# A change to a kernel

A Trainium2 kernel in raw Bass. Each change is traced through the code before it is run; then its result is given, and at the end why.

## The inputs

From the reference program:

~~~python
D_MODEL = 1024
BATCH = 1
SEQ = 1024
DEPTH = 1
GRID_W = 64
CTX_LEN = 256
LN_EPS = 1e-5
DEEPNORM_ALPHA = (2.0 * DEPTH) ** 0.25
DEEPNORM_BETA = (8.0 * DEPTH) ** -0.25
SSD_EXPAND = 2
D_INNER = SSD_EXPAND * D_MODEL
SSD_HEAD_DIM = 64
SSD_HEADS = D_INNER // SSD_HEAD_DIM
SSD_GROUPS = 4
SSD_STATE = 128
SSD_CHUNK = 128
CONV_W = 5
CONV_CH = D_INNER + 2 * SSD_GROUPS * SSD_STATE
ATTN_HEAD_DIM = 64
ATTN_Q_HEADS = 16
ATTN_KV_HEADS = 4
GQA_GROUP = ATTN_Q_HEADS // ATTN_KV_HEADS
ATTN_WIDTH = ATTN_Q_HEADS * ATTN_HEAD_DIM
KV_WIDTH = ATTN_KV_HEADS * ATTN_HEAD_DIM
WINDOW = 128
ATTN_BLOCK = 128
ATTN_SCALE = ATTN_HEAD_DIM ** -0.5
ROPE_BASE = 10000.0
ROPE_AXIS_DIM = ATTN_HEAD_DIM // 2
N_IN = D_INNER + CONV_CH + 2 * SSD_HEADS + ATTN_WIDTH + 2 * KV_WIDTH + 2 * D_MODEL
N_EXPERTS = 16
EXPERT_FF = 1024
CAPACITY_FACTOR = 2
kernel_name = "hybrid_ssd_swa_ecmoe_dit_block"
~~~

The reference program's inputs, by name, type and shape:

~~~text
x: float32 [1, 1024, 1024]
c: float32 [1, 1024]
ctx: float32 [1, 256, 1024]
c_ctx: float32 [1024]
w_ada: float32 [1, 1024, 6144]
b_ada: float32 [1, 6144]
w_in: float32 [1, 1024, 8768]
conv_w: float32 [1, 5, 3072]
conv_b: float32 [1, 3072]
a_log: float32 [1, 2, 32]
dt_bias: float32 [1, 2, 32]
d_skip: float32 [1, 32]
ssd_norm_w: float32 [1, 2048]
attn_sink: float32 [1, 16]
w_ssd_br: float32 [1, 2048, 1024]
w_attn_br: float32 [1, 1024, 1024]
w_o: float32 [1, 1024, 1024]
b_o: float32 [1, 1024]
ln1_g: float32 [1, 1024]
ln1_b: float32 [1, 1024]
w_router: float32 [1, 1024, 16]
w_gate_up: float32 [1, 16, 1024, 2048]
w_down: float32 [1, 16, 1024, 1024]
ln2_g: float32 [1, 1024]
ln2_b: float32 [1, 1024]
~~~

## The kernel

This version passes the check below. Parts that the changes do not touch are left out, as marked.

~~~python
from contextlib import ExitStack
import numpy as np
import concourse.bass as bass
from concourse import mybir
ALU = mybir.AluOpType
ACT = mybir.ActivationFunctionType
AX_X = mybir.AxisListType.X
F32 = mybir.dt.float32
F32R = mybir.dt.float32r
U32 = mybir.dt.uint32
ds = bass.ds
P = 128
D = 1024
KT = D // P
SEQ = 1024
CTX = 256
TOK = CTX + SEQ
NCHUNK = TOK // P
CCHUNK = CTX // P
LCHUNK = SEQ // P
D_INNER = 2048
GROUPS = 4
STATE = 128
CONV_W = 5
CONV_CH = D_INNER + 2 * GROUPS * STATE
HEADS = 32
HPG = HEADS // GROUPS
PDIM = 64
QH = 16
KVH = 4
HD = 64
GRID_W = 64
WINDOW = 128
FF = 1024
EXPERTS = 16
CAP = 2 * SEQ // EXPERTS
EPS = 1e-5
# ... lines 38 to 41 left out
XBC0 = Z0 + D_INNER
DT0 = XBC0 + CONV_CH
Q0 = DT0 + 2 * HEADS
K0 = Q0 + QH * HD
V0 = K0 + KVH * HD
G0 = V0 + KVH * HD
BLANK = WINDOW
KV_LAT0 = CTX + BLANK
KV_TOK = KV_LAT0 + SEQ + BLANK
def shape_constants():
    i = np.arange(P)
    upper = (i[:, None] <= i[None, :]).astype(np.float32)
    inv = 10000.0 ** (-np.arange(0, HD // 2, 2, dtype=np.float32) / (HD // 2))
    t = np.arange(SEQ)
    row = (t // GRID_W).astype(np.float32)[:, None] * inv[None, :]
    col = (t % GRID_W).astype(np.float32)[:, None] * inv[None, :]
# ... lines 58 to 80 left out
class Stage:
    def __init__(self, nc, inputs, out, ctx):
        self.nc, self.x, self.out, self.ctx = nc, inputs, out, ctx
        self.sems = []
        self.credits, self.credit_lines = 0, self.scratch("credit_lines", [P, P])
    def sem(self, name):
        self.sems.append(self.nc.alloc_semaphore(name=name))
        return self.sems[-1]
# ... lines 89 to 92 left out
    def credit(self, pool, sems):
        for sem in sems:
            line = self.credits
            self.credits += 1
            pool.dma_start(self.credit_lines[line:line + 1, :], self.squares[line:line + 1, 0:P]).then_inc(sem, 16)
    def scratch(self, name, shape):
        return self.nc.dram_tensor(name, shape, F32).ap()
def own(stack, nc, name, shape, dtype=F32):
# ... lines 101 to 324 stand in the diff
    PAD = 2 + CTX + 4 + SEQ + 2
    W_OUT = PAD - 4
    with ExitStack() as st:
        squares = own(st, nc, "squares", [P, 5, P])
        cos, sin = own(st, nc, "cos", [P, SEQ]), own(st, nc, "sin", [P, SEQ])
        taps = own(st, nc, "conv_taps", [P, NX, CONV_W + 1])
# ... lines 331 to 335 left out
        wide = own(st, nc, "f_out", [P, 2, TOK])
        zeros = own(st, nc, "f_zeros", [P, BLANK])
# ... lines 338 to 343 stand in the diff
        ident, rotate = squares[:, 0, :], squares[:, 4, :]
        tables_in = s.sem("f_tables_in")
        w_in = [s.sem(f"f_w_in{b}") for b in range(2)]
        hi_made, w_free = s.sem("f_hi_made"), s.sem("f_w_free")
        used, acc_free = s.sem("f_w_used"), s.sem("f_acc_free")
# ... lines 349 to 354 stand in the diff
        wide_out = [s.sem(f"f_wide_out{b}") for b in range(2)]
        turned_out = [s.sem(f"f_turned_out{b}") for b in range(2)]
        zeros_made, blanks_out = s.sem("f_zeros_made"), s.sem("f_blanks_out")
# ... lines 358 to 363 stand in the diff
            with eng.Fori(0, n // 2) as i:
                for b in range(2):
                    step(2 * i + (f0 + b), b, kind, i + f0 // 2, 2 * i + (w0 + b))
        with nc.Block() as block:
            @block.sync
            def _(sp):
                sp.dma_start(squares[:], s.squares.rearrange("p (a q) -> p a q", q=P)[:, 0:5, :]).then_inc(tables_in, 16)
# ... lines 371 to 381 stand in the diff
                pe.wait_ge(tables_in, 64)
                def product(f, b, ctx, after_turn=False):
                    pe.wait_ge(w_free, f + 3)
                    pe.wait_ge(acc_free, f + 1)
                    if after_turn:
                        pe.wait_ge(ctx_turned, f + 1)
                    outs = [(cxt[:, b, 0:CTX], 0, CTX)] if ctx else []
# ... lines 389 to 396 left out
                def turn(f, b):
                    pe.wait_ge(wide_made, f + 3)
                    pe.wait_ge(tp_free, f + 1)
                    for c in range(NCHUNK):
                        at = cxt[:, b, CTX + c * P:CTX + c * P + P] if c < CCHUNK else tp[:, (c - CCHUNK) * P:(c - CCHUNK) * P + P]
                        mm = nc.tensor.transpose(at, wide[:, b, c * P:c * P + P], ident)
                    mm.then_inc(tp_full, 1)
# ... lines 404 to 422 left out
                with pe.Fori(1, NQ // 2) as i:
                    product(2 * i + NX, 0, False)
                    rotated(2 * i + (NX - 1), 1)
                    product(2 * i + (NX + 1), 1, False)
                    rotated(2 * i + NX, 0)
                for f in range(NX + NQ, NX + NQK, 2):
                    product(f, 0, True)
                    rotated(f - 1, 1)
                    product(f + 1, 1, True)
                    rotated(f, 0)
# ... lines 433 to 443 stand in the diff
                act.sem_inc(ctx_turned, 2)
                def split_hi(f, b, turn):
                    act.wait_ge(w_in[b], 16 * turn + 16)
                    act.wait_ge(used, f + 1)
                    nc.scalar.copy(whi[:, b], w[:, b]).then_inc(hi_made, 1)
                def turned_copy(f, b, turn):
                    act.wait_ge(tp_full, f + 1)
                    act.wait_ge(turned_out[b], 16 * turn + 16)
                    nc.scalar.copy(turned[:, b, 0:CTX], cxt[:, b, CTX:2 * CTX]).then_inc(ctx_turned, 1)
                    nc.scalar.copy(turned[:, b, CTX:TOK], tp[:]).then_inc(tp_free, 1)
                def evacuate(f, b, kind, turn, within):
                    act.wait_ge(used, f + 3)
                    if kind == "xbc":
# ... lines 457 to 464 left out
                        nc.scalar.activation(wide[:, b, CTX:TOK], conv[:, b, 4 + CTX:W_OUT], ACT.Silu,
                                             bias=tap[:, b, CONV_W:CS]).then_inc(wide_made, 1)
# ... lines 467 to 507 left out
            def _(dve):
# ... lines 509 to 511 left out
                def split_lo(f, b):
                    dve.wait_ge(hi_made, f + 1)
                    nc.vector.tensor_tensor(wlo[:, b], w[:, b], whi[:, b].bitcast(F32), ALU.subtract).then_inc(w_free, 1)
                def convolve(f, b, kind, turn, within):
                    split_lo(f + 1, 1 - b)
                    dve.wait_ge(wide_made, f + 1)
                    cut = slice(f, f + 1) if isinstance(f, int) else ds(f, 1)
# ... lines 519 to 539 left out
                split_lo(NX + 2, 0)
                rotate_in(NX, 0, 0)
                def keep_lo(n):
                    b, a = n % 2, CTX if n < NQ else 0
                    dve.wait_ge(qk_hi_made, n + 1)
                    nc.vector.tensor_tensor(qlo[:, b, a:TOK], wide[:, b, a:TOK], qhi[:, b, a:TOK].bitcast(F32),
                                            ALU.subtract).then_inc(qk_lo_made, 1)
                for n in range(1, NQK):
                    split_lo(NX + n + 2, n % 2)
# ... lines 549 to 557 stand in the diff
                pool.memset(zeros[:], 0.0).then_inc(zeros_made, 1)
                pool.wait_ge(zeros_made, 1)
                for part in (qkH, qkL):
                    for a in (CTX, KV_LAT0 + SEQ):
                        pool.dma_start(part[QH * HD:, a:a + BLANK].rearrange("(f p) t -> p f t", p=P),
                                       zeros[:].unsqueeze(1).to_broadcast([P, NQK - NQ, BLANK])).then_inc(blanks_out, 16)
                def store(f, b, kind, turn, within):
                    row = within * P
# ... lines 566 to 575 left out
                def store_split(n):
                    b, rows = n % 2, slice(n * P, n * P + P)
                    pool.wait_ge(qk_lo_made, n + 1)
                    for part, kept in ((qkH, qhi), (qkL, qlo)):
                        pool.dma_start(part[rows, KV_LAT0:KV_LAT0 + SEQ], kept[:, b, CTX:TOK].bitcast(F32)).then_inc(qk_out[b], 16)
                        if n >= NQ:
                            pool.dma_start(part[rows, 0:CTX], kept[:, b, 0:CTX].bitcast(F32)).then_inc(qk_out[b], 16)
                pairs(pool, "xbc", store)
                for n in range(NQK):
                    store_split(n)
                pairs(pool, "gate", store)
# ... lines 587 to 592 stand in the diff
                    pool.wait_ge(turned_out[b], 16 * NX // 2 + 16)
def project_t_stage(s, hi, lo, zT, vT, dtT):
# ... lines 595 to 597 left out
    with ExitStack() as st:
# ... lines 599 to 603 left out
        acc = bank(st, nc, "t_acc", [P, 8, 512])
        w_in = [s.sem(f"t_w_in{b}") for b in range(2)]
        hi_made, w_free = s.sem("t_hi_made"), s.sem("t_w_free")
        acc_full, acc_free = s.sem("t_acc_full"), s.sem("t_acc_free")
        rows_out = [s.sem(f"t_rows_out{j}") for j in range(STAGED)]
        zeros_made, zeros_out = s.sem("t_zeros_made"), s.sem("t_zeros_out")
        wv = s.x["w_in"][0].rearrange("(k p) n -> p k n", p=P)
        with nc.Block() as block:
            @block.sync
            def _(sp):
                with sp.Fori(0, NZ // 2) as i:
                    for b in range(2):
                        sp.wait_ge(w_free, 2 * i + (b + 1))
                        sp.dma_start(w[:, b], wv[:, :, ds(1024 * i + (Z0 + 512 * b), 512)]).then_inc(w_in[b], 16)
                sp.wait_ge(w_free, NZ + 1)
                sp.dma_start(w[:, 0, :, 0:VW], wv[:, :, V0:V0 + VW]).then_inc(w_in[0], 16)
                sp.dma_start(w[:, 0, :, VW:VW + DW], wv[:, :, DT0:DT0 + DW]).then_inc(w_in[0], 16)
            @block.tensor
            def _(pe):
                def product(u, b, tiles, t0, width):
# ... lines 624 to 645 left out
                def tile(n, j, turn, func, width, t):
                    act.wait_ge(acc_full, n + 1)
                    act.wait_ge(rows_out[j], 16 * turn)
                    nc.scalar.activation(rows[:, j, 0:width], acc[:, t % 8, 0:width], func).then_inc(acc_free, 1)
# ... lines 650 to 667 left out
            def _(dve):
                dve.sem_inc(w_free, 2)
                def split_lo(u, b, width):
                    dve.wait_ge(hi_made, u + 1)
                    nc.vector.tensor_tensor(wlo[:, b, :, 0:width], w[:, b, :, 0:width],
                                            whi[:, b, :, 0:width].bitcast(F32), ALU.subtract).then_inc(w_free, 1)
# ... lines 674 to 699 left out
def decay_stage(s, dtT, tabs, cumrow, logrow):
    nc = s.nc
    W = 2 * HEADS
    CUM, ECUM, DT, WX, DEC = range(5)
# ... lines 704 to 708 left out
        bias, alog = own(st, nc, "d_bias", [P, W]), own(st, nc, "d_alog", [P, W])
# ... lines 710 to 719 left out
        loaded, step, act_done = s.sem("d_loaded"), s.sem("d_step"), s.sem("d_act_done")
        sums_done, rows_done, copied, stored = s.sem("d_sums_done"), s.sem("d_rows_done"), s.sem("d_copied"), s.sem("d_stored")
# ... lines 722 to 744 left out
                def then(ins):
                    nonlocal done
                    done += 1
                    ins.then_inc(step, 1)
                    dve.wait_ge(step, done)
# ... lines 750 to 832 left out
        add = bank(st, nc, "s_add", [P, 2, D_INNER])
# ... lines 834 to 842 left out
            def _(sp):
                first_use = []
                for pair in PAIRS:
                    first_use += [c for c in pair if c not in first_use]
                for c in first_use:
                    sp.dma_start(xb[:, c], xbcT[c * P:c * P + P, 0:XB]).then_inc(loaded[c], 16)
                    sp.dma_start(weights[:, c], tabs[c, :, 3 * 2 * HEADS:].rearrange("p (k n) -> p k n", k=2)).then_inc(loaded[c], 16)
            @block.gpsimd
            def _(pool):
                for n, chunks in enumerate(PAIRS):
                    for d, c in enumerate(chunks):
                        pool.wait_ge(loaded[c], 32)
                        if n >= 2:
                            pool.wait_ge(added, 2 * (n - 2) + d + 1)
                        nc.gpsimd.tensor_tensor(heads(xw[:, d, n % 2]), heads(xb[:, c, 0:D_INNER]), column(c, WX, d), ALU.mult).then_inc(xw_made, 1)
# ... lines 858 to 884 left out
            def _(act):
                for n in range(CCHUNK, NCHUNK):
                    for d, c in enumerate(PAIRS[n]):
                        act.wait_ge(made, 2 * n + d + 1)
                        act.dma_start(before[d, c - CCHUNK], state[:, d, n % 2]).then_inc(kept[d][n % 2], 16)
                for d in range(2):
                    for b in range(2):
                        act.wait_ge(kept[d][b], 16 * LCHUNK // 2)
def scan_output_stage(s, xbcT, xbcF, zT, tabs, cumrow, logrow, before, yT):
    nc = s.nc
    V = nc.vector
    G = GROUPS
    LANES = 4
# ... lines 898 to 901 left out
    NB = 3
    UNITS = LCHUNK * G
    ECUM, DT = 1, 2
# ... lines 905 to 919 left out
        part, pre = own(st, nc, "y_part", [P, 2, 2, 512]), own(st, nc, "y_pre", [P, 2, 512])
# ... lines 921 to 932 left out
        skip_made, sum_step, y_made, carrier = (s.sem(f"y_{n}") for n in ("skip_made", "sum_step", "y_made", "carrier"))
# ... lines 934 to 1164 left out
def attention_stage(s, qkH, qkL, vT, aF):
    nc = s.nc
    V = nc.vector
# ... lines 1168 to 1179 left out
    ENDS = [T for T in range(LAST) if T + 1 == LAST or TILES[T + 1][1] != TILES[T][1]]
# ... lines 1181 to 1187 left out
        ident = own(st, nc, "a_ident", [P, P])
# ... lines 1189 to 1200 left out
        cols, inverse = own(st, nc, "a_cols", [P, 2, QH, P]), own(st, nc, "a_inverse", [HD, QH, P])
# ... lines 1202 to 1205 left out
        tp = a_ps[0:QH, 0, 0:P]
# ... lines 1207 to 1212 left out
        scored, maxed, negated, turned = (s.sem(f"a_{n}") for n in ("scored", "maxed", "negated", "turned"))
# ... lines 1214 to 1217 left out
        divided, cols_out, carrier, sp_carrier = (s.sem(f"a_{n}") for n in ("divided", "cols_out", "carrier", "sp_carrier"))
# ... lines 1219 to 1479 left out
            def _(pool):
                G_ = nc.gpsimd
                G_.memset(k2[HD:P].bitcast(F32), 1.0).then_inc(k2_ones, 1)
                for j in range(QB):
                    G_.memset(q2[HD:P, j].bitcast(F32), 0.0).then_inc(q2_blank, 1)
def branch_stage(s, yT, aF, gF, mF):
    nc = s.nc
    V = nc.vector
# ... lines 1488 to 1492 left out
        ident = own(st, nc, "b_ident", [P, P])
# ... lines 1494 to 1498 left out
        ssq, mean, root = (own(st, nc, f"b_{n}", [P, 2]) for n in ("ssq", "mean", "root"))
        hi, lo = own(st, nc, "b_hi", [P, KW, HALF], F32R), own(st, nc, "b_lo", [P, KW, HALF], F32R)
# ... lines 1501 to 1504 left out
        part = own(st, nc, "b_part", [P, HALF])
        tp = bank(st, nc, "b_tp", [P, KY, P])
        acc = bank(st, nc, "b_acc", [P, 2, 2, 512])
        carrier = s.sem("b_carrier")
        const_in, w_in = s.sem("b_const_in"), s.sem("b_w_in")
# ... lines 1510 to 1513 left out
        y_free, squared, rooted, step, scaled, turned, full_made = (s.sem(f"b_{n}") for n in (
            "y_free", "squared", "rooted", "step", "scaled", "turned", "full_made"))
# ... lines 1516 to 1590 left out
                def split_lo(f, b):
                    dve.wait_ge(w_hi, f + 1)
                    V.tensor_tensor(wlo[:, b], w[:], whi[:, b].bitcast(F32), ALU.subtract).then_inc(w_split, 1)
# ... lines 1594 to 1670 left out
            def _(pool):
                s.credit(pool, m_out)
                for half in range(2):
                    with pool.Fori(0, FT // 2) as i:
                        for b in range(2):
                            pool.wait_ge(m_made, 2 * i + (half * FT + b + 3))
                            pool.dma_start(mF[ds(2 * P * i + P * b, P), half * HALF:half * HALF + HALF], m[:, b]).then_inc(m_out[b], 16)
                for b in range(2):
                    pool.wait_ge(m_out[b], 16 * FT + 16)
def residual_stage(s, mod, mF, h2T, affT, moe):
    nc = s.nc
    V = nc.vector
# ... lines 1683 to 1686 left out
        ident = own(st, nc, "r_ident", [P, P])
# ... lines 1688 to 1697 left out
        stats, mv, root = own(st, nc, "r_stats", [P, 2, 2, 6]), own(st, nc, "r_mv", [P, 2, 2]), own(st, nc, "r_root", [P, 2, 2])
# ... lines 1699 to 1701 left out
        acc = bank(st, nc, "r_acc", [P, 2, D])
        tp = bank(st, nc, "r_tp", [P, KT, P])
        const_in, rows_in, w_hi, w_split = s.sem("r_const_in"), s.sem("r_rows_in"), s.sem("r_w_hi"), s.sem("r_w_split")
        w_in, m_in, x_in = ([s.sem(f"r_{n}{b}") for b in range(2)] for n in ("w_in", "m_in", "x_in"))
        kept_out, h2_out = ([s.sem(f"r_{n}{b}") for b in range(2)] for n in ("kept_out", "h2_out"))
        m_hi, m_split, multiplied = s.sem("r_m_hi"), s.sem("r_m_split"), s.sem("r_multiplied")
        rows_made, x_scaled, base_made, gated, y_made, step = (s.sem(f"r_{n}") for n in ("rows_made", "x_scaled", "base_made", "gated", "y_made", "step"))
        squared, rooted, gain1, gain2, scaled1, scaled2 = (s.sem(f"r_{n}") for n in ("squared", "rooted", "gain1", "gain2", "scaled1", "scaled2"))
        x1_made, x1_kept, h2_made, turned, cols_made, routed, logits_kept = (s.sem(f"r_{n}") for n in (
            "x1_made", "x1_kept", "h2_made", "turned", "cols_made", "routed", "logits_kept"))
# ... lines 1712 to 1716 left out
                def load_w(n):
                    sp.dma_start(w[:, n % 2], s.x["w_o"][0].rearrange("(k p) n -> p k n", p=P)[:, :, WP * n:WP * n + WP]).then_inc(w_in[n % 2], 16)
# ... lines 1719 to 1722 left out
                def load_x(n):
                    if n >= 2:
                        sp.wait_ge(x_scaled, n - 1)
                    sp.dma_start(x[:, n % 2], s.x["x"][0, n * P:n * P + P, :]).then_inc(x_in[n % 2], 16)
# ... lines 1727 to 1765 left out
                def turn(n):
                    pe.wait_ge(h2_made, n + 1)
                    if n >= 1:
                        pe.wait_ge(logits_kept, n)
                    for k in range(KT):
                        mm = nc.tensor.transpose(tp[:, k, :], h2[:, n % 2, k * P:k * P + P], ident[:])
                    mm.then_inc(turned, 1)
# ... lines 1773 to 1867 left out
                def then(ins):
                    nonlocal steps
                    steps += 1
                    ins.then_inc(step, 1)
                    dve.wait_ge(step, steps)
                def split_lo(n):
                    dve.wait_ge(m_hi, n + 1)
                    if n >= 2:
                        dve.wait_ge(multiplied, n - 1)
                    V.tensor_tensor(mlo[:, n % 2], m[:, n % 2], mhi[:, n % 2].bitcast(F32), ALU.subtract).then_inc(m_split, 1)
# ... lines 1878 to 1953 left out
def expert_stage(s, mod, affT, h2T, moe):
    nc = s.nc
    V = nc.vector
    ROUNDS = CAP // 8
    RAW, SPLIT = 8, 4
# ... lines 1959 to 1962 left out
    HALF = SEQ // 2
    RB = 3
    with ExitStack() as st:
        ident, reverse = own(st, nc, "e_ident", [P, P]), own(st, nc, "e_reverse", [P, P])
# ... lines 1967 to 1971 left out
        first, far, gap, token_f = (own(st, nc, f"e_{n}", [P, EXPERTS]) for n in ("first", "far", "gap", "token_f"))
# ... lines 1973 to 1985 left out
        tp = bank(st, nc, "e_tp", [P, KT, P])
# ... lines 1987 to 1991 left out
        w_in = [s.sem(f"e_w_in{j}") for j in range(RAW)]
# ... lines 1993 to 1996 left out
        y_out, scattered, carrier = s.sem("e_y_out"), s.sem("e_scattered"), s.sem("e_carrier")
        x_turned, x_hi, x_split = s.sem("e_x_turned"), s.sem("e_x_hi"), s.sem("e_x_split")
# ... lines 1999 to 2247 left out
def output_stage(s, moe):
    nc = s.nc
    V = nc.vector
    BATCHES = ((0, 2), (2, 5), (5, 8))
    LN_G, LN_B = range(2)
    with ExitStack() as st:
        rowv = own(st, nc, "o_rows", [P, 2, D])
        x, y = own(st, nc, "o_x", [P, LCHUNK, D]), own(st, nc, "o_y", [P, LCHUNK, D])
        stats, mv = own(st, nc, "o_stats", [P, LCHUNK, 2, 6]), own(st, nc, "o_mv", [P, LCHUNK, 2])
        inv, root, shift = (own(st, nc, f"o_{n}", [P, LCHUNK]) for n in ("inv", "root", "shift"))
# ... lines 2258 to 2260 left out
        measured, step, squared, rooted, shifted, normed, gained, made, stored = (s.sem(f"o_{n}") for n in (
# ... lines 2262 to 2310 left out
            def _(act):
                for k, (a, b) in enumerate(BATCHES):
                    act.wait_ge(squared, k + 1)
                    nc.scalar.activation(root[:, a:b], inv[:, a:b], ACT.Sqrt).then_inc(rooted, 1)
                    act.wait_ge(shifted, k + 1)
                    for n in range(a, b):
                        if n >= 4:
                            act.wait_ge(gained, n - 3)
                        nc.scalar.activation(n_ps[:, n % 4], x[:, n], ACT.Identity, scale=root[:, n:n + 1], bias=shift[:, n:n + 1]).then_inc(normed, 1)
            @block.gpsimd
            def _(pool):
                pool.wait_ge(rows_in, 32)
                for n in range(LCHUNK):
                    pool.wait_ge(gained, n + 1)
                    nc.gpsimd.tensor_tensor(y[:, n], y[:, n], rowv[:, LN_B], ALU.add).then_inc(made, 1)
def program(nc, inputs, out, constants):
    with ExitStack() as ctx:
        s = Stage(nc, inputs, out, ctx)
        s.squares, s.cosine, s.sine, s.masks, s.edges, s.lanes = (constants[n] for n in ("squares", "cosine", "sine", "masks", "edges", "lanes"))
        mod = s.scratch("mod", [2, 6 * D])
        xbcF, xbcT = s.scratch("xbcF", [CONV_CH, TOK]), s.scratch("xbcT", [TOK, CONV_CH])
        qkH, qkL = s.scratch("qkH", [(QH + KVH) * HD, KV_TOK]), s.scratch("qkL", [(QH + KVH) * HD, KV_TOK])
        gF = s.scratch("gF", [2 * D, SEQ])
        zT, vT = s.scratch("zT", [SEQ, D_INNER]), s.scratch("vT", [KV_TOK, KVH * HD])
        dtT = s.scratch("dtT", [TOK, 2 * HEADS])
        tabs, cumrow = s.scratch("tabs", [NCHUNK, P, 5 * 2 * HEADS]), s.scratch("cumrow", [LCHUNK, 2, 2 * HEADS, P])
        logrow = s.scratch("logrow", [LCHUNK, 2, 2 * HEADS, P])
        before = s.scratch("before", [2, LCHUNK, STATE, D_INNER])
        yT = s.scratch("yT", [SEQ, D_INNER])
        aF = s.scratch("aF", [QH * HD, SEQ])
# ... lines 2341 to 2351 stand in the diff
        states_stage(s, xbcT, tabs, before)
        scan_output_stage(s, xbcT, xbcF, zT, tabs, cumrow, logrow, before, yT)
        attention_stage(s, qkH, qkL, vT, aF)
        s.recycle()
        branch_stage(s, yT, aF, gF, mF)
        residual_stage(s, mod, mF, h2T, affT, moe)
        expert_stage(s, mod, affT, h2T, moe)
# ... lines 2359 to 2384 left out
~~~

## The check

Each version is built for the chip and then run in the instruction-level simulator with its race detector on. The run must end, and the outputs must be finite and agree with the reference within bounds. A version can fail by a data race, a semaphore race, a deadlock, NaN or inf, wrong values, a read of memory that it has not written, or a refusal by the build. The simulator fills memory that was never written with NaN and refuses most reads of bytes that still belong to an earlier tile.

## Change 1, to the kernel above

~~~diff
--- before.py
+++ after.py
@@ -101,224 +101,147 @@
     return stack.enter_context(nc.sbuf_tensor(name, shape, dtype))
 def bank(stack, nc, name, shape, dtype=F32):
     return stack.enter_context(nc.psum_tensor(name, shape, dtype))
-def adaln_stage(s, mod):
+def front_stage(s, hi, lo):
     nc = s.nc
-    NB = 2 * D // 512
+    V = nc.vector
+    BLOCKS = 2 * D // 512
+    NT = 4
+    TR = 3
+    ON_DVE = (2, 5, 8)
     with ExitStack() as st:
-        cond = own(st, nc, "cond", [P, 2, KT])
-        act_c = own(st, nc, "act_c", [P, 2, KT])
-        w = own(st, nc, "w_ada_t", [P, 2, KT, 512])
-        bias = own(st, nc, "b_ada_t", [2, 2 * D])
-        row = own(st, nc, "mod_row", [2, 2 * D])
-        acc = bank(st, nc, "mod_acc", [P, 2, 512])
-        cond_in, bias_in, silu_done = s.sem("cond_in"), s.sem("bias_in"), s.sem("cond_silu")
-        w_in = [s.sem(f"ada_w_in{b}") for b in range(2)]
-        w_free, acc_free = s.sem("ada_w_free"), s.sem("mod_acc_free")
-        stored = s.sem("mod_stored")
+        ident = own(st, nc, "n_ident", [P, P])
+        cond, act_c = own(st, nc, "n_cond", [P, 2, KT]), own(st, nc, "n_act_c", [P, 2, KT])
+        w = own(st, nc, "n_w", [P, BLOCKS, KT, 512])
+        bias, ones = own(st, nc, "n_bias", [1, 2 * D]), own(st, nc, "n_ones", [1, 2])
+        colm = own(st, nc, "n_cols", [P, 2, 2, KT])
+        x = own(st, nc, "n_x", [P, NCHUNK, D])
+        h = own(st, nc, "n_h", [P, TR, KT, P])
+        stats, mv = own(st, nc, "n_stats", [P, NCHUNK, 2, 6]), own(st, nc, "n_mv", [P, NCHUNK, 2])
+        inv, root = own(st, nc, "n_inv", [P, NCHUNK]), own(st, nc, "n_root", [P, NCHUNK])
+        tp = bank(st, nc, "n_tp", [P, TR, KT, P])
+        mod_ps = bank(st, nc, "n_mod_ps", [P, 2, KT, 2])
+        cond_in, bias_in, ident_in, silu_done, ones_made = (s.sem(f"n_{n}") for n in ("cond_in", "bias_in", "ident_in", "silu_done", "ones_made"))
+        w_in, x_in = [s.sem(f"n_w_in{b}") for b in range(BLOCKS)], [s.sem(f"n_x_in{n}") for n in range(NCHUNK)]
+        step, squared, rooted, normed, turned, mods_made, cols_made = (s.sem(f"n_{n}") for n in (
+            "step", "squared", "rooted", "normed", "turned", "mods_made", "cols_made"))
+        h_made, h_hi, lo_dve, lo_pool = (s.sem(f"n_{n}") for n in ("h_made", "h_hi", "lo_dve", "lo_pool"))
         wv = s.x["w_ada"][0].rearrange("(p k) n -> p k n", k=KT)
+        def tokens(n):
+            return slice(n * P, n * P + P)
+        def split_before(n):
+            on_dve = sum(j in ON_DVE for j in range(n))
+            return on_dve, n - on_dve
         with nc.Block() as block:
             @block.sync
             def _(sp):
+                def load_x(n):
+                    src = s.x["ctx"][0, tokens(n), :] if n < CCHUNK else s.x["x"][0, tokens(n - CCHUNK), :]
+                    sp.dma_start(x[:, n], src).then_inc(x_in[n], 16)
+                def load_w(b):
+                    sp.dma_start(w[:, b], wv[:, :, 512 * b:512 * b + 512]).then_inc(w_in[b], 16)
                 sp.dma_start(cond[:, 0, :], s.x["c"][0].rearrange("(p k) -> p k", k=KT)).then_inc(cond_in, 16)
                 sp.dma_start(cond[:, 1, :], s.x["c_ctx"].rearrange("(p k) -> p k", k=KT)).then_inc(cond_in, 16)
-                for r in range(2):
-                    sp.dma_start(bias[r:r + 1, :], s.x["b_ada"][:, 0:2 * D]).then_inc(bias_in, 16)
-                with sp.Fori(0, NB // 2) as i:
-                    for b in range(2):
-                        sp.wait_ge(w_free, 2 * i + b + 1)
-                        sp.dma_start(w[:, b], wv[:, :, ds(1024 * i + 512 * b, 512)]).then_inc(w_in[b], 16)
+                load_x(0)
+                load_w(0)
+                sp.dma_start(bias[:], s.x["b_ada"][:, 0:2 * D]).then_inc(bias_in, 16)
+                sp.dma_start(ident[:], s.squares[:, 0:P]).then_inc(ident_in, 16)
+                load_x(1)
+                load_x(2)
+                load_w(1)
+                load_x(3)
+                load_x(4)
+                load_w(2)
+                load_x(5)
+                load_w(3)
+                for n in range(6, NCHUNK):
+                    load_x(n)
             @block.scalar
             def _(act):
                 act.wait_ge(cond_in, 32)
                 nc.scalar.activation(act_c[:], cond[:], ACT.Silu).then_inc(silu_done, 1)
+                for n in range(NCHUNK):
+                    act.wait_ge(squared, n + 1)
+                    nc.scalar.activation(root[:, n:n + 1], inv[:, n:n + 1], ACT.Sqrt).then_inc(rooted, 1)
+                for n in range(NCHUNK):
+                    act.wait_ge(h_made, KT * n + KT)
+                    nc.scalar.copy(hi[:, :, tokens(n)], h[:, n % TR]).then_inc(h_hi, 1)
             @block.tensor
             def _(pe):
-                pe.sem_inc(w_free, 2)
+                def mods(b):
+                    pe.wait_ge(w_in[b], 16)
+                    for t in range(NT):
+                        kind, j = divmod(b * NT + t, KT)
+                        cols = slice(P * t, P * t + P)
+                        for k in range(KT):
+                            nc.tensor.matmul(mod_ps[:, kind, j, :], w[:, b, k, cols], act_c[:, :, k], start=(k == 0), stop=False)
+                        mm = nc.tensor.matmul(mod_ps[:, kind, j, :], bias[:, 512 * b + P * t:512 * b + P * t + P], ones[:], start=False, stop=True)
+                    mm.then_inc(mods_made, 1)
+                def turn(n):
+                    pe.wait_ge(normed, n + 1)
+                    if n >= TR:
+                        pe.wait_ge(h_made, KT * (n - TR + 1))
+                    for k in range(KT):
+                        mm = nc.tensor.transpose(tp[:, n % TR, k, :], x[:, n, k * P:k * P + P], ident[:])
+                    mm.then_inc(turned, 1)
                 pe.wait_ge(silu_done, 1)
-                with pe.Fori(0, NB // 2) as i:
-                    for b in range(2):
-                        pe.wait_ge(w_in[b], 16 * i + 16)
-                        pe.wait_ge(acc_free, 2 * i + b + 1)
-                        for k in range(KT):
-                            mm = nc.tensor.matmul(acc[0:2, b, :], act_c[:, :, k], w[:, b, k, :],
-                                                  start=(k == 0), stop=(k == KT - 1))
-                        mm.then_inc(w_free, 1)
+                pe.wait_ge(ones_made, 1)
+                pe.wait_ge(bias_in, 16)
+                pe.wait_ge(ident_in, 16)
+                for b in range(BLOCKS):
+                    mods(b)
+                    if b < TR:
+                        turn(b)
+                for n in range(TR, NCHUNK):
+                    turn(n)
             @block.vector
             def _(dve):
-                dve.sem_inc(acc_free, 2)
-                dve.wait_ge(bias_in, 32)
-                with dve.Fori(0, NB // 2) as i:
-                    for b in range(2):
-                        dve.wait_ge(w_free, 2 * i + b + 3)
-                        nc.vector.tensor_tensor(row[:, ds(1024 * i + 512 * b, 512)], acc[0:2, b, :],
-                                                bias[:, ds(1024 * i + 512 * b, 512)], ALU.add).then_inc(acc_free, 1)
+                def normalise(n):
+                    dve.wait_ge(x_in[n], 16)
+                    V.bn_stats(stats[:, n, 0, :], x[:, n, 0:512]).then_inc(step, 1)
+                    V.bn_stats(stats[:, n, 1, :], x[:, n, 512:1024]).then_inc(step, 1)
+                    dve.wait_ge(step, 4 * n + 2)
+                    V.bn_aggr(mv[:, n], stats[:, n]).then_inc(step, 1)
+                    dve.wait_ge(step, 4 * n + 3)
+                    V.tensor_scalar(inv[:, n:n + 1], mv[:, n, 1:2], EPS, None, ALU.add).then_inc(step, 1)
+                    dve.wait_ge(step, 4 * n + 4)
+                    V.reciprocal(inv[:, n:n + 1], inv[:, n:n + 1]).then_inc(squared, 1)
+                def centre(n):
+                    dve.wait_ge(rooted, n + 1)
+                    V.tensor_scalar(x[:, n], x[:, n], mv[:, n, 0:1], root[:, n:n + 1], ALU.subtract, ALU.mult).then_inc(normed, 1)
+                def modulate(n):
+                    which = 1 if n < CCHUNK else 0
+                    dve.wait_ge(turned, n + 1)
+                    if n >= TR:
+                        on_dve, on_pool = split_before(n - TR + 1)
+                        dve.wait_ge(lo_dve, on_dve)
+                        dve.wait_ge(lo_pool, on_pool)
+                    for k in range(KT):
+                        V.tensor_scalar(h[:, n % TR, k, :], tp[:, n % TR, k, :], colm[:, 1, which, k:k + 1], colm[:, 0, which, k:k + 1],
+                                        ALU.mult, ALU.add).then_inc(h_made, 1)
+                def keep_lo(n):
+                    dve.wait_ge(h_hi, n + 1)
+                    V.tensor_tensor(lo[:, :, tokens(n)], h[:, n % TR], hi[:, :, tokens(n)].bitcast(F32), ALU.subtract).then_inc(lo_dve, 1)
+                V.memset(ones[:], 1.0).then_inc(ones_made, 1)
+                for n in range(NCHUNK):
+                    normalise(n)
+                    if n >= 1:
+                        centre(n - 1)
+                centre(NCHUNK - 1)
+                dve.wait_ge(mods_made, BLOCKS)
+                V.tensor_scalar(colm[:, 1].rearrange("p r k -> p k r"), mod_ps[:, 1], 1.0, None, ALU.add).then_inc(cols_made, 1)
+                V.tensor_copy(colm[:, 0].rearrange("p r k -> p k r"), mod_ps[:, 0]).then_inc(cols_made, 1)
+                dve.wait_ge(cols_made, 2)
+                for n in range(NCHUNK):
+                    modulate(n)
+                    if n - 1 in ON_DVE:
+                        keep_lo(n - 1)
             @block.gpsimd
             def _(pool):
-                pool.wait_ge(acc_free, NB + 2)
-                pool.dma_start(mod[:, 0:2 * D], row[:]).then_inc(stored, 16)
-                pool.wait_ge(stored, 16)
-def norm_stage(s, mod, hi, lo):
-    nc = s.nc
-    DONE = 2 * D
-    with ExitStack() as st:
-        ident = own(st, nc, "ident1", [P, P])
-        colm = own(st, nc, "mod_cols", [P, 4, KT])
-        x = own(st, nc, "x_in", [P, 2, D])
-        xn = own(st, nc, "x_norm", [P, 2, D])
-        stats = own(st, nc, "ln_stats", [P, 2, 6])
-        mv = own(st, nc, "ln_mv", [P, 2])
-        rstd = own(st, nc, "ln_rstd", [P, 2])
-        carrier = s.sem("ln_carrier")
-        h = own(st, nc, "h_full", [P, 2, KT, P])
-        tp = bank(st, nc, "ln_tp", [P, 2, KT, P])
-        cond, act_c = own(st, nc, "cond2", [P, 2, KT]), own(st, nc, "act_c2", [P, 2, KT])
-        w = own(st, nc, "w_ada2", [P, 2, KT, 512])
-        bias, ones = own(st, nc, "b_ada2", [1, 2, 512]), own(st, nc, "ones2", [1, 2])
-        modrows = own(st, nc, "mod_rows", [4 * KT, P])
-        row = own(st, nc, "mod_row2", [2, 2, 512])
-        acc = bank(st, nc, "mod_acc2", [P, 2, 512])
-        cols_ps = bank(st, nc, "mod_cols_ps", [P, 512])
-        cond_in, silu_done, ones_made = s.sem("cond2_in"), s.sem("cond2_silu"), s.sem("ones2_made")
-        ada_in = [s.sem(f"ada2_w_in{b}") for b in range(2)]
-        ada_used, ada_kept, cols_turned = s.sem("ada2_used"), s.sem("ada2_kept"), s.sem("mod_cols_turned")
-        ada_out, ada_read = s.sem("ada2_out"), s.sem("ada2_read")
-        wv = s.x["w_ada"][0].rearrange("(p k) n -> p k n", k=KT)
-        ident_in, cols_in = s.sem("ident1_in"), s.sem("mod_cols_in")
-        x_in = [s.sem(f"x_in{b}") for b in range(2)]
-        x_free, turned = s.sem("x_free"), s.sem("x_turned")
-        var_ready, root_ready, chain = s.sem("ln_var"), s.sem("ln_root"), s.sem("ln_chain")
-        hi_ready = s.sem("h_hi_ready")
-        chain2 = s.sem("ln_chain2")
-        STEPS, STEPS2 = 5, 3
-        def staggered(eng, first, second):
-            def pair(n, b, turn, m):
-                first(n + 1, 1 - b, turn)
-                second(n, b, m)
-            first(0, 0, 0)
-            pair(0, 0, 0, 0)
-            pair(1, 1, 1, 0)
-            with eng.Fori(0, LCHUNK // 2 - 1) as i:
-                pair(2 * i + 2, 0, i + 1, 2)
-                pair(2 * i + 3, 1, i + 2, 2)
-            pair(NCHUNK - 2, 0, NCHUNK // 2 - 1, 2)
-            second(NCHUNK - 1, 1, 2)
-        with nc.Block() as block:
-            @block.sync
-            def _(sp):
-                sp.dma_start(ident[:], s.squares[:, 0:P]).then_inc(ident_in, 16)
-                for j, (r, part) in enumerate([(1, 0), (1, 1), (0, 0), (0, 1)]):
-                    sp.dma_start(modrows[KT * j:KT * j + KT, :],
-                                 mod[r:r + 1, part * D:part * D + D].rearrange("o (k p) -> (o k) p", p=P)).then_inc(cols_in, 16)
-                def load(src, t, b, n):
-                    sp.wait_ge(x_free, n + 1)
-                    sp.dma_start(x[:, b], src).then_inc(x_in[b], 16)
-                for t in range(CCHUNK):
-                    load(s.x["ctx"][0, t * P:t * P + P, :], t, t % 2, t)
-                sp.dma_start(cond[:, 0, :], s.x["c"][0].rearrange("(p k) -> p k", k=KT)).then_inc(cond_in, 16)
-                sp.dma_start(cond[:, 1, :], s.x["c_ctx"].rearrange("(p k) -> p k", k=KT)).then_inc(cond_in, 16)
-                with sp.Fori(0, LCHUNK // 2) as i:
-                    for b in range(2):
-                        load(s.x["x"][0, ds((2 * i + b) * P, P), :], None, b, 2 * i + b + CCHUNK)
-                        sp.wait_ge(ada_used, 2 * i + b + 1)
-                        sp.dma_start(w[:, b], wv[:, :, ds(1024 * i + (DONE + 512 * b), 512)]).then_inc(ada_in[b], 16)
-                        sp.dma_start(bias[:, b], s.x["b_ada"][:, ds(1024 * i + (DONE + 512 * b), 512)]).then_inc(ada_in[b], 16)
-            @block.vector
-            def _(dve):
-                dve.sem_inc(x_free, 2)
-                dve.memset(ones[:], 1.0).then_inc(ones_made, 1)
-                dve.wait_ge(cols_turned, 1)
-                turned_cols = cols_ps[:, 0:4 * KT].rearrange("p (j k) -> p j k", k=KT)
-                dve.tensor_scalar(colm[:, 1::2, :], turned_cols[:, 1::2, :], 1.0, None, ALU.add).then_inc(chain, 1)
-                dve.tensor_copy(colm[:, 0::2, :], turned_cols[:, 0::2, :]).then_inc(chain, 1)
-                def normalise(n, b, turn):
-                    at = 2 + STEPS * n
-                    def then(ins, k):
-                        ins.then_inc(chain, 1)
-                        dve.wait_ge(chain, at + k)
-                    dve.wait_ge(x_in[b], 16 * turn + 16)
-                    nc.vector.bn_stats(stats[:, 0, :], x[:, b, 0:512]).then_inc(chain, 1)
-                    then(nc.vector.bn_stats(stats[:, 1, :], x[:, b, 512:1024]), 2)
-                    dve.sem_inc(carrier, 1)
-                    then(nc.vector.bn_aggr(mv[:], stats[:]), 3)
-                    then(nc.vector.tensor_scalar(rstd[:, 0:1], mv[:, 1:2], EPS, None, ALU.add), 4)
-                    then(nc.vector.reciprocal(rstd[:, 1:2], rstd[:, 0:1]), 5)
-                    nc.vector.tensor_scalar(rstd[:, 0:1], rstd[:, 1:2], 1.0, None, ALU.mult).then_inc(var_ready, 1)
-                    dve.wait_ge(root_ready, n + 1)
-                    if not isinstance(n, int) or n > 1:
-                        dve.wait_ge(turned, n - 1)
-                    nc.vector.tensor_scalar(xn[:, b], x[:, b], mv[:, 0:1], rstd[:, 1:2],
-                                            ALU.subtract, ALU.mult).then_inc(x_free, 1)
-                    dve.wait_ge(x_free, n + 3)
-                def modulate(n, b, m):
-                    at = STEPS2 * n
-                    def then(ins, k):
-                        ins.then_inc(chain2, 1)
-                        dve.wait_ge(chain2, at + k)
-                    dve.wait_ge(turned, n + 1)
-                    if isinstance(n, int) and n == 0:
-                        dve.wait_ge(chain, 2)
-                    then(nc.vector.tensor_tensor(h[:, b], tp[:, b], colm[:, m + 1, :].unsqueeze(2).to_broadcast([P, KT, P]),
-                                                 ALU.mult), 1)
-                    then(nc.vector.tensor_tensor(h[:, b], h[:, b], colm[:, m, :].unsqueeze(2).to_broadcast([P, KT, P]),
-                                                 ALU.add), 2)
-                    dve.wait_ge(hi_ready, n + 1)
-                    cut = slice(n * P, n * P + P) if isinstance(n, int) else ds(n * P, P)
-                    then(nc.vector.tensor_tensor(lo[:, :, cut], h[:, b], hi[:, :, cut].bitcast(F32), ALU.subtract), 3)
-                staggered(dve, normalise, modulate)
-            @block.scalar
-            def _(act):
-                def take_root(n, b, turn):
-                    act.wait_ge(var_ready, n + 1)
-                    nc.scalar.activation(rstd[:, 1:2], rstd[:, 0:1], ACT.Sqrt).then_inc(root_ready, 1)
-                def round_off(n, b, m):
-                    act.wait_ge(chain2, STEPS2 * n + 2)
-                    cut = slice(n * P, n * P + P) if isinstance(n, int) else ds(n * P, P)
-                    nc.scalar.copy(hi[:, :, cut], h[:, b]).then_inc(hi_ready, 1)
-                    if m:
-                        act.wait_ge(ada_used, n + 1)
-                        act.wait_ge(ada_read, n - 1)
-                        nc.scalar.copy(row[:, b, :], acc[0:2, b, :]).then_inc(ada_kept, 1)
-                act.wait_ge(cond_in, 32)
-                nc.scalar.activation(act_c[:], cond[:], ACT.Silu).then_inc(silu_done, 1)
-                staggered(act, take_root, round_off)
-            @block.tensor
-            def _(pe):
-                pe.sem_inc(ada_used, 2)
-                pe.wait_ge(ident_in, 16)
-                pe.wait_ge(cols_in, 64)
-                nc.tensor.transpose(cols_ps[:, 0:4 * KT], modrows[:], ident[0:4 * KT, 0:4 * KT]).then_inc(cols_turned, 1)
-                def more_mod(j, b, i):
-                    pe.wait_ge(ada_in[b], 32 * i + 32)
-                    pe.wait_ge(ada_kept, j + 1)
-                    for k in range(KT):
-                        nc.tensor.matmul(acc[0:2, b, :], act_c[:, :, k], w[:, b, k, :], start=(k == 0), stop=False)
-                    nc.tensor.matmul(acc[0:2, b, :], ones[:], bias[:, b],
-                                     start=False, stop=True).then_inc(ada_used, 1)
-                def tile(n, b):
-                    pe.wait_ge(x_free, n + 3)
-                    for k in range(KT):
-                        mm = nc.tensor.transpose(tp[:, b, k, :], xn[:, b, k * P:k * P + P], ident[:])
-                    mm.then_inc(turned, 1)
-                for t in range(CCHUNK):
-                    tile(t, t % 2)
-                pe.wait_ge(silu_done, 1)
-                pe.wait_ge(ones_made, 1)
-                with pe.Fori(0, LCHUNK // 2) as i:
-                    for b in range(2):
-                        tile(2 * i + b + CCHUNK, b)
-                        more_mod(2 * i + b, b, i)
-            @block.gpsimd
-            def _(pool):
-                pool.sem_inc(ada_kept, 2)
-                pool.sem_inc(ada_read, 2)
-                with pool.Fori(0, LCHUNK // 2) as i:
-                    for b in range(2):
-                        j = 2 * i + b
-                        pool.wait_ge(ada_kept, j + 3)
-                        pool.dma_start(mod[:, ds(1024 * i + (DONE + 512 * b), 512)], row[:, b, :]).then_inc(ada_out, 16)
-                        pool.wait_ge(ada_out, 16 * j + 16)
-                        pool.sem_inc(ada_read, 1)
-def project_f_stage(s, hi, lo, xbcF, xbcT, qkH, qkL, gF):
+                for n in range(NCHUNK):
+                    if n not in ON_DVE:
+                        pool.wait_ge(h_hi, n + 1)
+                        nc.gpsimd.tensor_tensor(lo[:, :, tokens(n)], h[:, n % TR], hi[:, :, tokens(n)].bitcast(F32), ALU.subtract).then_inc(lo_pool, 1)
+def project_f_stage(s, mod, hi, lo, xbcF, xbcT, qkH, qkL, gF):
     nc = s.nc
     NX, NQK, NG = CONV_CH // P, (QH + KVH) * HD // P, 2 * D // P
     NQ = QH * HD // P
@@ -338,6 +261,9 @@
         turned = own(st, nc, "t_out", [P, 2, TOK])
         qhi, qlo = own(st, nc, "qk_hi", [P, 2, TOK], F32R), own(st, nc, "qk_lo", [P, 2, TOK], F32R)
         tap = own(st, nc, "conv_tap_cols", [P, 2, CONV_W + 1])
+        cond, act_c = own(st, nc, "f_cond", [P, KT]), own(st, nc, "f_act_c", [P, KT])
+        ada_w, ada_sum = own(st, nc, "f_ada_w", [P, 2, D]), own(st, nc, "f_ada_sum", [P, 2, D])
+        ada_bias, ada_row, ones = own(st, nc, "f_ada_bias", [1, 2, D]), own(st, nc, "f_ada_row", [1, D]), own(st, nc, "f_ones", [P, 1])
         lat = bank(st, nc, "f_lat", [P, 2, SEQ])
         cxt = bank(st, nc, "f_ctx", [P, 2, 2 * CTX])
         tp = bank(st, nc, "f_tp", [P, SEQ])
@@ -349,6 +275,9 @@
         conv_step, wide_made = s.sem("f_conv_step"), s.sem("f_wide_made")
         tp_full, tp_free = s.sem("f_tp_full"), s.sem("f_tp_free")
         ctx_turned = s.sem("f_ctx_turned")
+        cond_in, silu_done, ones_made = s.sem("f_cond_in"), s.sem("f_silu_done"), s.sem("f_ones_made")
+        ada_in, ada_bias_in = [s.sem(f"f_ada_in{b}") for b in range(2)], [s.sem(f"f_ada_bias_in{b}") for b in range(2)]
+        ada_step, ada_summed, ada_made, ada_out = s.sem("f_ada_step"), s.sem("f_ada_summed"), s.sem("f_ada_made"), s.sem("f_ada_out")
         rot_step = s.sem("f_rot_step")
         qk_hi_made, qk_lo_made = s.sem("f_qk_hi_made"), s.sem("f_qk_lo_made")
         qk_out = [s.sem(f"f_qk_out{b}") for b in range(2)]
@@ -358,6 +287,9 @@
         CS = CONV_W + 1
         wv = s.x["w_in"][0].rearrange("(k p) n -> p k n", p=P)
         NF = NX + NQK + NG
+        REST = 4
+        PARTS = REST * KT
+        wa = s.x["w_ada"][0].rearrange("(p k) n -> p k n", k=KT)
         def pairs(eng, kind, step):
             f0, n = {"xbc": (0, NX), "q": (NX, NQ), "k": (NX + NQ, NQK - NQ), "gate": (NX + NQK, NG - 2)}[kind]
             w0 = NQ if kind == "k" else 0
@@ -371,11 +303,36 @@
                 sp.dma_start(cos[:], s.cosine).then_inc(tables_in, 16)
                 sp.dma_start(sin[:], s.sine).then_inc(tables_in, 16)
                 sp.dma_start(taps[:], s.x["taps"]).then_inc(tables_in, 16)
-                for col, f0, n in ((XBC0, 0, NX), (Q0, NX, NQK), (G0, NX + NQK, NG)):
+                sp.dma_start(cond[:], s.x["c"][0].rearrange("(p k) -> p k", k=KT)).then_inc(cond_in, 16)
+                for col, f0, n in ((XBC0, 0, NX), (Q0, NX, NQK)):
                     with sp.Fori(0, n // 2) as i:
                         for b in range(2):
                             sp.wait_ge(w_free, 2 * i + (f0 + b + 1))
                             sp.dma_start(w[:, b], wv[:, :, ds(2 * P * i + (col + P * b), P)]).then_inc(w_in[b], 16)
+                def load_rest(j):
+                    c, k = divmod(j, KT)
+                    if j >= 2:
+                        sp.wait_ge(ada_step, j - 1)
+                    sp.dma_start(ada_w[:, j % 2], wa[:, k, (2 + c) * D:(3 + c) * D]).then_inc(ada_in[j % 2], 16)
+                    if k == 0:
+                        if c >= 2:
+                            sp.wait_ge(ada_made, c - 1)
+                        sp.dma_start(ada_bias[:, c % 2], s.x["b_ada"][:, (2 + c) * D:(3 + c) * D]).then_inc(ada_bias_in[c % 2], 16)
+                def store_rest(c):
+                    sp.wait_ge(ada_made, c + 1)
+                    sp.dma_start(mod[0:1, (2 + c) * D:(3 + c) * D], ada_row[:]).then_inc(ada_out, 16)
+                for n in range(NG):
+                    sp.wait_ge(w_free, NX + NQK + n + 1)
+                    sp.dma_start(w[:, n % 2], wv[:, :, G0 + P * n:G0 + P * n + P]).then_inc(w_in[n % 2], 16)
+                    if n == 0:
+                        load_rest(0)
+                        load_rest(1)
+                    if n >= 1 and 2 * n + 1 < PARTS:
+                        load_rest(2 * n)
+                        load_rest(2 * n + 1)
+                    if n >= 5 and n % 4 == 1:
+                        store_rest(n // 4 - 1)
+                store_rest(REST - 1)
             @block.tensor
             def _(pe):
                 pe.sem_inc(used, 2)
@@ -433,11 +390,25 @@
                 product(NX + NQK, 0, False)
                 rotated(NX + NQK - 1, 1)
                 product(NX + NQK + 1, 1, False)
-                with pe.Fori(1, NG // 2) as i:
-                    for b in range(2):
-                        product(2 * i + (NX + NQK + b), b, False)
+                def sum_rest(c):
+                    pe.wait_ge(ada_step, KT * c + KT)
+                    if c:
+                        pe.wait_ge(ada_made, c)
+                    for half in range(2):
+                        mm = nc.tensor.matmul(tp[0:1, 512 * half:512 * half + 512], ones[:], ada_sum[:, c % 2, 512 * half:512 * half + 512], start=True, stop=True)
+                    mm.then_inc(ada_summed, 1)
+                for n in range(2, NG):
+                    product(NX + NQK + n, n % 2, False)
+                    if n == 2:
+                        pe.wait_ge(ones_made, 1)
+                        pe.wait_ge(rot_step, 2 * NQK)
+                    if n >= 5 and n % 4 == 1:
+                        sum_rest(n // 4 - 1)
+                sum_rest(REST - 1)
             @block.scalar
             def _(act):
+                act.wait_ge(cond_in, 16)
+                nc.scalar.activation(act_c[:], cond[:], ACT.Silu).then_inc(silu_done, 1)
                 act.sem_inc(acc_free, 2)
                 act.sem_inc(wide_made, 2)
                 act.sem_inc(tp_free, 1)
@@ -549,9 +520,32 @@
                     rotate_in(NX + n, n % 2, n)
                     keep_lo(n - 1)
                 keep_lo(NQK - 1)
-                with dve.Fori(1, NG // 2) as i:
-                    split_lo(2 * i + (NX + NQK), 0)
-                    split_lo(2 * i + (NX + NQK + 1), 1)
+                def add_rest(j):
+                    c, k = divmod(j, KT)
+                    dve.wait_ge(ada_in[j % 2], 16 * (j // 2) + 16)
+                    if k == 0:
+                        if c >= 2:
+                            dve.wait_ge(ada_summed, c - 1)
+                        nc.vector.tensor_scalar(ada_sum[:, c % 2], ada_w[:, j % 2], act_c[:, k:k + 1], None, ALU.mult).then_inc(ada_step, 1)
+                    else:
+                        dve.wait_ge(ada_step, j)
+                        nc.vector.scalar_tensor_tensor(ada_sum[:, c % 2], ada_w[:, j % 2], act_c[:, k:k + 1], ada_sum[:, c % 2], ALU.mult, ALU.add).then_inc(ada_step, 1)
+                def make_row(c):
+                    dve.wait_ge(ada_summed, c + 1)
+                    dve.wait_ge(ada_bias_in[c % 2], 16 * (c // 2) + 16)
+                    if c:
+                        dve.wait_ge(ada_out, 16 * c)
+                    nc.vector.tensor_tensor(ada_row[:], tp[0:1, :], ada_bias[:, c % 2], ALU.add).then_inc(ada_made, 1)
+                nc.vector.memset(ones[:], 1.0).then_inc(ones_made, 1)
+                dve.wait_ge(silu_done, 1)
+                for n in range(NG):
+                    if n >= 2:
+                        split_lo(NX + NQK + n, n % 2)
+                    add_rest(2 * n)
+                    add_rest(2 * n + 1)
+                    if n >= 5 and n % 4 == 1:
+                        make_row(n // 4 - 1)
+                make_row(REST - 1)
             @block.gpsimd
             def _(pool):
                 s.credit(pool, turned_out)
@@ -587,6 +581,7 @@
                 for b in range(2):
                     store(NF - 2 + b, b, "gate", NF // 2 - 1, NG - 2 + b)
                 pool.wait_ge(blanks_out, 64)
+                pool.wait_ge(ada_out, 16 * REST)
                 for b in range(2):
                     pool.wait_ge(qk_out[b], 16 * (NQK + NQK - NQ))
                     pool.wait_ge(wide_out[b], 16 * (NF - NQK) // 2)
@@ -2341,11 +2336,10 @@
         mF, h2T = s.scratch("mF", [D, SEQ]), s.scratch("h2T", [SEQ, D])
         affT = s.scratch("affT", [EXPERTS, SEQ])
         moe = s.scratch("moe", [SEQ, D])
-        adaln_stage(s, mod)
         with ExitStack() as st:
             hi, lo = own(st, nc, "h_hi", [P, KT, TOK], F32R), own(st, nc, "h_lo", [P, KT, TOK], F32R)
-            norm_stage(s, mod, hi, lo)
-            project_f_stage(s, hi, lo, xbcF, xbcT, qkH, qkL, gF)
+            front_stage(s, hi, lo)
+            project_f_stage(s, mod, hi, lo, xbcF, xbcT, qkH, qkL, gF)
             project_t_stage(s, hi, lo, zT, vT, dtT)
         s.recycle()
         decay_stage(s, dtT, tabs, cumrow, logrow)
~~~

### Trace

1. Hunks in order.
 - `front_stage` replaces `adaln_stage` and `norm_stage`. New tiles are `w` (4 blocks), `x` (10 chunks), `h` (3 slots), PSUM `tp` (3 slots) and `mod_ps`, with new semaphores. Pool and DVE share the `lo` split.
 - `project_f_stage` gains `mod`, the tiles `cond`, `act_c`, `ada_w`, `ada_sum`, `ada_bias`, `ada_row`, `ones`, and semaphores `f_ada_*`.
 - SP's gate loop is unrolled, with `load_rest` and `store_rest`.
 - PE gains `sum_rest` into `tp[0:1]`; ACT gains a Silu.
 - DVE gains `add_rest` and `make_row`; Pool gains a wait on `ada_out`.
 - `program` drops the two old calls.

2. Does the front stage fit SBUF? Bytes per partition: `hi`+`lo` 81920, ident 512, cond+act_c 128, w 4·8·512·4 = 65536, bias 8192, ones 8, colm 128, x 40960, h 12288, stats 480, mv 80, inv+root 80. The sum is 210312. The Trainium skill's SBUF page gives about 208 KiB usable. That leaves about 2,500, and rounding the small tiles up costs well under 200. It fits. PSUM: `tp` is 3·4096 bytes, six banks; `mod_ps` is 128 bytes, one bank. Seven of eight.

3. Sixteen accumulation groups share one bank in `mod_ps`. Does `start=(k == 0)` harm an earlier group? Each group runs its eight products and the bias product before the next starts. The skill's PSUM page says that `first_mm` clears the bits of the bank but not its data, and finished groups add nothing more. Bits of the current two columns stay set until its bias product. Closed. The operands agree: `w[:, b, k, cols]` is [128,128], `act_c[:, :, k]` is [128,2], bias [1,128] against ones [1,2], output [128,2]. Both `w` and `cond` place row p·8+k at (p, k).

4. Meaning of the columns: b=0, t=0 gives kind 0, j 0; b=3, t=3 gives 15, kind 1, j 7. Kind 1 gets +1.0 and multiplies, kind 0 adds, and `which` is 1 for context. The removed code used parts 1 and 0 and row 1 for context alike. DVE reads `mod_ps` only after `mods_made` 4, and no PE write to that bank follows.

5. `normalise(n)`: `step` rises by four each trip. n=0 waits 2, 3, 4; n=5 waits 22, 23, 24; n=9 waits 38, 39, 40. Only DVE increments it, and each wait covers all prior increments. `reciprocal` raises `squared`, ACT waits n+1 and writes `root`, `centre` waits `rooted` n+1. The removed `sem_inc(carrier, 1)` before `bn_aggr` ordered no data by itself; the wait on `step` still stands before `bn_aggr`. The in-place `centre` uses identical patterns, so no partial overlap arises.

6. PE order: mods 0, turn 0, mods 1, turn 1, mods 2, turn 2, mods 3, turn 3 and on. Can it lock? DVE's normalise and centre loops wait only on loads, ACT and DVE's own earlier instructions. ACT's square roots precede its copies, and none waits on PE. turn(3) waits `h_made` 8, given by modulate(0), which needs `mods_made` 4, already issued before turn(3). turn(9) waits 8·7 = 56, modulate(6). No cycle, and the `tp` slot is free by then.

7. `h` slots: modulate(3) needs slot 0 of chunk 0. `split_before(1)` is (0, 1), so it waits `lo_pool` 1. modulate(5): `split_before(3)` is (1, 2), chunk 2 done by DVE, and `keep_lo(2)` was issued after modulate(3). modulate(9): `split_before(7)` is (2, 5). Each `lo` follows `h_hi`, so ACT's read is covered too. keep_lo(8) comes after modulate(9). Every chunk gets one writer.

8. Is Pool's `tensor_tensor` legal? All three operands are SBUF; Pool touches no PSUM here. An F32R output written by Pool is new in the printed lines; the Trainium skill does not say that it is barred. The last `lo` writes have no waiter inside the block, so the next stage's read relies on the end of `nc.Block`, which is not printed and not judged. This stays a small risk.

9. Project stage, space: about 28.7 KB is added, and lines 331 to 335 are left out, so the total cannot be formed. `lat`, `cxt` and `tp` use all eight banks, with none added.

10. SP gate loop: n=0 loads w and parts 0, 1. n=1 loads w, then part 2 waits `ada_step` 1, after both w blocks that the DVE query/key loop still needs. n=5 loads w, part 10 (`ada_step` 9), part 11 (10), then waits `ada_made` 1. n=15 loads parts 30 and 31. Last, `store_rest(3)`. All 32 parts load once.

11. Does n=5 lock? `make_row(0)` needs `ada_summed` 1. PE gives it after product 5, which needs split_lo of gate 5, issued on DVE before its add_rest(10). Its w block was loaded before SP's wait. ACT's evacuation for product 5 concerns gate 3. The same shape holds at 9, 13 and the end. `load_rest(16)` waits `ada_made` 1 and `load_rest(24)` waits 2, both given by then. No cycle.

12. Semaphores: `ada_in[b]` gets its next load only after `ada_step` shows that the prior part was consumed, so each wait of 16 has one source. `ada_bias_in` is likewise gated by `ada_made`. `ada_out` has one store in flight, since make_row(c) waits 16·c. Pool's final 64 equals four stores. No ambiguous count.

13. Buffers: `ada_sum[c % 2]` is overwritten at c=2 after `ada_summed` 1 and at c=3 after 2. Later k waits `ada_step` j, so the DVE chain is ordered. `act_c` is guarded by `silu_done`, `ones` by `ones_made`. `make_row` reads one PSUM input.

14. `tp` reuse is the riskiest access: PE writes `tp[0:1]` after rotations that DVE read there. PE waits `rot_step` 2·NQK = 20 at n=2. The body that counts `rot_step` is left out. However, product(NX+NQK+2) also waits for `w_free` from a split_lo that DVE issues after every rotation and after `keep_lo(NQK - 1)`, which waits on `qk_hi_made` 10. ACT's `turned_copy` belongs to the earlier part. From one row to the next, `ada_made` c guards the write. Nothing printed contradicts the order.

15. `mod` now gets only row 0, columns 2D to 6D. The first 2D were for the removed norm stage. Readers in the later stages are left out; latent outputs need row 0 by the old mapping. The product sum_p sum_k act·w plus bias equals the old row.

16. Forecast: no fault follows from the printed lines. The riskiest new access, PE's write to `tp[0:1]`, is closed by the `rot_step` and `w_free` waits, and the `h` slots by `lo_dve` and `lo_pool`. What remains open is space in the project stage, the Pool F32R write, the hidden rotation count, the block end and the readers of `mod`. A pass is expected.

Verdict before the run: it passes the check (chance of passing: 75 in 100).

### Result

The version passed the check. It also gave the right result on a Trainium2 chip.

## Why change 1 passed

A near version deadlocked:

~~~text
DeadlockException: Deadlock detected!
simulate(): machine quiescent with 6 timeline(s) still parked — deadlock:
  Core 0: DVE waits for PE, PE waits for DVE.
  The program has branches, so an instruction said to be still to come may never run.
  Core 0: DVE is stuck at I-2869 (TensorScalarPtr, kernel.py:529): f_ada_summed (Sem149) is 0 and must be >= 1. PE I-1859 (Matmult, kernel.py:398) would add 1, but comes 50 instructions after I-1808, where PE is stuck; 3 more instructions would add to it.
[cut]
~~~

From that version to this one:

~~~diff
--- before.py
+++ after.py
@@ -263,6 +263,6 @@
         tap = own(st, nc, "conv_tap_cols", [P, 2, CONV_W + 1])
         cond, act_c = own(st, nc, "f_cond", [P, KT]), own(st, nc, "f_act_c", [P, KT])
-        ada_w, ada_sum = own(st, nc, "f_ada_w", [P, 2, D]), own(st, nc, "f_ada_sum", [P, D])
-        ada_bias, ada_row, ones = own(st, nc, "f_ada_bias", [1, D]), own(st, nc, "f_ada_row", [1, D]), own(st, nc, "f_ones", [P, 1])
+        ada_w, ada_sum = own(st, nc, "f_ada_w", [P, 2, D]), own(st, nc, "f_ada_sum", [P, 2, D])
+        ada_bias, ada_row, ones = own(st, nc, "f_ada_bias", [1, 2, D]), own(st, nc, "f_ada_row", [1, D]), own(st, nc, "f_ones", [P, 1])
         lat = bank(st, nc, "f_lat", [P, 2, SEQ])
         cxt = bank(st, nc, "f_ctx", [P, 2, 2 * CTX])
@@ -277,5 +277,5 @@
         ctx_turned = s.sem("f_ctx_turned")
         cond_in, silu_done, ones_made = s.sem("f_cond_in"), s.sem("f_silu_done"), s.sem("f_ones_made")
-        ada_in, ada_bias_in = [s.sem(f"f_ada_in{b}") for b in range(2)], s.sem("f_ada_bias_in")
+        ada_in, ada_bias_in = [s.sem(f"f_ada_in{b}") for b in range(2)], [s.sem(f"f_ada_bias_in{b}") for b in range(2)]
         ada_step, ada_summed, ada_made, ada_out = s.sem("f_ada_step"), s.sem("f_ada_summed"), s.sem("f_ada_made"), s.sem("f_ada_out")
         rot_step = s.sem("f_rot_step")
@@ -316,7 +316,7 @@
                     sp.dma_start(ada_w[:, j % 2], wa[:, k, (2 + c) * D:(3 + c) * D]).then_inc(ada_in[j % 2], 16)
                     if k == 0:
-                        if c:
-                            sp.wait_ge(ada_made, c)
-                        sp.dma_start(ada_bias[:], s.x["b_ada"][:, (2 + c) * D:(3 + c) * D]).then_inc(ada_bias_in, 16)
+                        if c >= 2:
+                            sp.wait_ge(ada_made, c - 1)
+                        sp.dma_start(ada_bias[:, c % 2], s.x["b_ada"][:, (2 + c) * D:(3 + c) * D]).then_inc(ada_bias_in[c % 2], 16)
                 def store_rest(c):
                     sp.wait_ge(ada_made, c + 1)
@@ -396,5 +396,5 @@
                         pe.wait_ge(ada_made, c)
                     for half in range(2):
-                        mm = nc.tensor.matmul(tp[0:1, 512 * half:512 * half + 512], ones[:], ada_sum[:, 512 * half:512 * half + 512], start=True, stop=True)
+                        mm = nc.tensor.matmul(tp[0:1, 512 * half:512 * half + 512], ones[:], ada_sum[:, c % 2, 512 * half:512 * half + 512], start=True, stop=True)
                     mm.then_inc(ada_summed, 1)
                 for n in range(2, NG):
@@ -525,16 +525,16 @@
                     dve.wait_ge(ada_in[j % 2], 16 * (j // 2) + 16)
                     if k == 0:
-                        if c:
-                            dve.wait_ge(ada_summed, c)
-                        nc.vector.tensor_scalar(ada_sum[:], ada_w[:, j % 2], act_c[:, k:k + 1], None, ALU.mult).then_inc(ada_step, 1)
+                        if c >= 2:
+                            dve.wait_ge(ada_summed, c - 1)
+                        nc.vector.tensor_scalar(ada_sum[:, c % 2], ada_w[:, j % 2], act_c[:, k:k + 1], None, ALU.mult).then_inc(ada_step, 1)
                     else:
                         dve.wait_ge(ada_step, j)
-                        nc.vector.scalar_tensor_tensor(ada_sum[:], ada_w[:, j % 2], act_c[:, k:k + 1], ada_sum[:], ALU.mult, ALU.add).then_inc(ada_step, 1)
+                        nc.vector.scalar_tensor_tensor(ada_sum[:, c % 2], ada_w[:, j % 2], act_c[:, k:k + 1], ada_sum[:, c % 2], ALU.mult, ALU.add).then_inc(ada_step, 1)
                 def make_row(c):
                     dve.wait_ge(ada_summed, c + 1)
-                    dve.wait_ge(ada_bias_in, 16 * c + 16)
+                    dve.wait_ge(ada_bias_in[c % 2], 16 * (c // 2) + 16)
                     if c:
                         dve.wait_ge(ada_out, 16 * c)
-                    nc.vector.tensor_tensor(ada_row[:], tp[0:1, :], ada_bias[:], ALU.add).then_inc(ada_made, 1)
+                    nc.vector.tensor_tensor(ada_row[:], tp[0:1, :], ada_bias[:, c % 2], ALU.add).then_inc(ada_made, 1)
                 nc.vector.memset(ones[:], 1.0).then_inc(ones_made, 1)
                 dve.wait_ge(silu_done, 1)
~~~

DVE's order was the likeliest place for a break. `add_rest(8)`, the start of row 1, runs at n=4, while PE issues `sum_rest(0)` only after `product` of gate 5. That product waits on `w_free`, raised by the `split_lo` that DVE issues at n=5.

In the near version `add_rest(8)` had `if c: dve.wait_ge(ada_summed, c)`. The message shows DVE stuck there, at a TensorScalarPtr with `f_ada_summed` 0, its increment queued behind PE's stuck I-1808. That PE waits there on gate 5's `w_free` is likely; the cut message does not print it.

Here `if c >= 2` with `ada_sum[:, c % 2]` lets row 1 start in the other slot without waiting for `ada_summed`. Row 2 (j=16, n=8) needs `ada_summed` 1, which depends on the gate 5 split at n=5; row 3 (j=24, n=12) needs 2, which depends on the split at n=9.

SP had a like cycle: `load_rest(8)` at n=4 waited `ada_made` 1 before loading gate 5's weights. `if c >= 2` and two bias slots remove that too; the printed message does not name SP.

The deciding rule comes from the code: each queue runs its waits in order, so a wait must not need a later instruction of its own queue.

The trace in hindsight. Step 11 decided it: it follows `make_row(0)` through product 5 to a split issued earlier, and clears SP's waits for parts 16 and 24. It never takes up DVE's own wait at `add_rest(16)` and `add_rest(24)`; step 13 uses those waits for overwriting only, not for a cycle. Step 16 named `tp[0:1]` the riskiest access, whereas the near version broke at the row start.

Steps 8, 9, 14 and 15 rested partly on left-out lines. The pass settles for this build the project-stage space and Pool's F32R write, and in the checked run the hidden rotation count, the block end and the readers of `mod`. The chip result also came out right.

To carry over. When work is threaded into several in-order queues, check at each row start that a buffer-reuse wait does not need a product whose input that same queue issues later, and count whether a second slot moves the wait past it.
